# A change to a kernel

A Trainium2 kernel in raw Bass. Each change is traced through the code before it is run; then its result is given, and at the end why.

## The inputs

From the reference program:

~~~python
D_MODEL = 1024
BATCH = 1
SEQ = 512
DEPTH = 2
DEC_BATCH = 8
DEC_SEQ = 1
PAST_LEN = 1024
PAGE_SIZE = 128
N_MIXERS = 2
N_SWA_LAYERS = (DEPTH + 1) // 2
N_SSM_LAYERS = DEPTH // 2
HEAD_DIM = 64
N_HEADS = D_MODEL // HEAD_DIM
N_KV_HEADS = 4
GQA_GROUP = N_HEADS // N_KV_HEADS
WINDOW = 128
ATTN_BLOCK = WINDOW
CACHE_WIN = min(WINDOW, PAST_LEN)
PROMPT_WIN = min(WINDOW, SEQ)
SSM_GROUP = 16
N_SSM_GROUPS = D_MODEL // SSM_GROUP
SSM_STATE = 64
D_FF = 2816
CONV_W = 3
RMS_EPS = 1e-6
DT_MIN = 1e-3
DT_MAX = 1e-1
kernel_name = "swa_sink_s5_convffn_hybrid_step"
F32 = jnp.float32
~~~

The reference program's inputs, by name, type and shape:

~~~text
x_prompt: float32 [1, 512, 1024]
x_sample: float32 [8, 1, 1024]
cache_k: float32 [1, 8, 128, 4, 64]
cache_v: float32 [1, 8, 128, 4, 64]
state_ssm_re: float32 [1, 8, 64, 64]
state_ssm_im: float32 [1, 8, 64, 64]
state_conv: float32 [2, 8, 2, 5632]
norm_mix: float32 [2, 1024]
norm_ffn: float32 [2, 1024]
w_qkv: float32 [1, 1024, 1536]
w_o: float32 [1, 1024, 1024]
q_norm: float32 [1, 64]
k_norm: float32 [1, 64]
sinks: float32 [1, 16]
ssm_a_re: float32 [1, 64, 64]
ssm_a_im: float32 [1, 64, 64]
ssm_log_dt: float32 [1, 64]
ssm_b_re: float32 [1, 64, 64, 16]
ssm_b_im: float32 [1, 64, 64, 16]
ssm_c_re: float32 [1, 64, 16, 64]
ssm_c_im: float32 [1, 64, 16, 64]
ssm_d: float32 [1, 1024]
w_glu: float32 [1, 1024, 2048]
w_up: float32 [2, 1024, 5632]
conv_w: float32 [2, 3, 5632]
conv_b: float32 [2, 5632]
w_down: float32 [2, 2816, 1024]
~~~

## The kernel

This version passes the check below. Parts that the changes do not touch are left out, as marked.

~~~python
import math
from contextlib import ExitStack
import concourse.bass as bass
from concourse import mybir
ALU = mybir.AluOpType
ACT = mybir.ActivationFunctionType
AX = mybir.AxisListType
F32 = mybir.dt.float32
F32R = mybir.dt.float32r
BF16 = mybir.dt.bfloat16
P = 128
D, SEQ, NS = 1024, 512, 8
TOK = SEQ + NS
HALF = TOK // 2
KT = D // P
FF, F2 = 2816, 5632
NPAIR = FF // P // 2
HEADS, HD, KVH = 16, 64, 4
QK = (HEADS + KVH) // 2
NB = SEQ // P
GROUPS, GC, ST = 64, 16, 64
CH = 8
NC = SEQ // CH
GP = GROUPS // 2
JQ = 4
NJ = GP // JQ
# ... lines 27 to 31 left out
STAGES = [("qkv", "wqkv", 0, 12, KT), ("wo", "wo", 0, 8, KT)]
# ... lines 33 to 38 left out
BASE, _u = {}, 0
for _s in STAGES:
    BASE[_s[0]] = _u
    _u += _s[3]
ORDER = [s[0] for s in STAGES]
INFO = {s[0]: s for s in STAGES}
NORM_OF = {"qkv": 0, "up00": 1, "up10": 3}
# ... lines 46 to 52 left out
def qkv_tile(n, b):
    return 2 * n + b + (8 if isinstance(n, int) and n < 2 else -4)
def trunk_program(nc, i, o):
    with ExitStack() as ctx:
        sems = {}
        def sem(name):
            if name not in sems:
                sems[name] = ctx.enter_context(nc.semaphore(name))
            return sems[name]
        cur = [(nc.sbuf_base + 63) // 64 * 64]
        def place(name, cols, dt=F32, at=None):
            size = (cols * (2 if dt == BF16 else 4) + 31) // 32 * 32
            off = cur[0] if at is None else at
            if at is None:
                cur[0] += size
            t = nc.alloc_sbuf_tensor_at(name, [P, cols], dt, offset=off)
            return t, off
        x, _ = place("x", KT * TOK)
        w_raw, w_hi, w_lo, w_end = [], [], [], []
# ... lines 72 to 77 left out
        hx_lo, _ = place("hx_lo", KT * TOK, F32R)
        hid_hi, D0 = place("hid_hi", NPAIR * TOK, F32R)
        hid_lo, _ = place("hid_lo", NPAIR * TOK, F32R)
        op_hi, _ = place("op_hi", KT * TOK, F32R, at=D0)
        op_lo, _ = place("op_lo", KT * TOK, F32R, at=D0 + 4 * KT * TOK)
        D1 = cur[0]
        XW = NC + NS + 1
        UW = NC + 2 * NS
        YW = NC + NS
        cur[0] += 4 * (GROUPS * UW + 2 * GP * XW)
        qkvT, _ = place("qkvT", 12 * TOK, at=D1)
        vtok, _ = place("vtok", NB * 256, at=D1 + 48 * TOK)
        vc, _ = place("vc", NS * 256, at=D1 + 48 * TOK + 4096)
        kc, _ = place("kc", NS * 256, at=D0 + 8 * KT * TOK)
        new_rows, _ = place("new_rows", 512, at=D0 + 8 * KT * TOK + 8192)
        probs = [place(f"probs{b}", NB * 256, at=HX + 4096 * b)[0] for b in range(6)]
        probsT = [place(f"probsT{b}", 7 * P, at=HX + 24576 + 3584 * b)[0] for b in range(2)]
        mask, _ = place("mask", 256, at=HX + 31744)
        ksT, _ = place("ksT", NS * 2 * P, at=D0 + 25088)
        s_st, _ = place("s_st", P, at=D0 + 20864)
        s_pr, _ = place("s_pr", P, at=D0 + 21376)
        s_pT, _ = place("s_pT", P, at=D0 + 21888)
        q_new, _ = place("q_new", 8 * NS, at=HX + 32768)
        qn_sq, _ = place("qn_sq", 8 * NS, at=D0 + 22400)
        kp = [place("kp0", TOK, at=D0 + 8 * KT * TOK + 10240)[0]]
        k_rms = [place(f"k_rms{b}", TOK, at=D0 + 16384 + 2080 * b)[0] for b in range(2)]
        qn_rms, _ = place("qn_rms", 8 * NS, at=D0 + 20544)
        up_row = [place(f"up_row{b}", UCOL, at=D1 + 2112 * b)[0] for b in range(2)]
        conv = [place(f"conv{b}", TOK, at=D1 + 4224 + 2112 * b)[0] for b in range(2)]
        silu_g, _ = place("silu_g", TOK, at=D1 + 8448)
        hid, _ = place("hid", TOK, at=D1 + 10560)
        toep, _ = place("toep", CH * GROUPS * GC, at=D0)
# ... lines 110 to 113 left out
        wst, _ = place("wst", GP * 2 * P, at=HX)
        yc = [place(f"yc{b}", CH * P, at=HX + 4 * CH * P * b)[0] for b in range(2)]
        u_in, _ = place("u_in", GROUPS * UW, at=D1)
        xst, _ = place("xst", GP * 2 * XW, at=D1 + 4 * GROUPS * UW)
        hg, _ = place("hg", KT * TOK, at=D1 + 4 * GROUPS * UW)
        z_hi, _ = place("z_hi", KT * TOK, F32R, at=D1)
        z_lo, _ = place("z_lo", KT * TOK, F32R, at=D1 + 4 * GROUPS * UW)
        glu_in = [place(f"glu_in{b}", TOK, at=D0 + 2112 * b)[0] for b in range(2)]
        glu_out, _ = place("glu_out", TOK, at=D0 + 4224)
        ones, _ = place("ones", P)
        head_mean, _ = place("head_mean", P)
        q_rms, _ = place("q_rms", 8 * 2 * NB)
        nq_rms, _ = place("nq_rms", 8 * 2 * NB)
        kq_gain, _ = place("kq_gain", 1)
        ident, _ = place("ident", P)
        ident16, _ = place("ident16", P, BF16)
        masks, _ = place("masks", 1024, BF16)
        gains, _ = place("gains", 4 * KT)
        qk_gain, _ = place("qk_gain", 2)
        dskip, _ = place("dskip", GROUPS)
        step_sel, _ = place("step_sel", CH)
        rstd_u, _ = place("rstd_u", UW)
        sink, _ = place("sink", HEADS)
        nsink, _ = place("nsink", HEADS)
        sink_row, _ = place("sink_row", 1)
        nsink_row, _ = place("nsink_row", 1)
        eps, _ = place("eps", 1)
        soft, _ = place("soft", 6 * 12)
        s_soft, _ = place("s_soft", 8)
        sq = [place(f"sq{b}", TOK)[0] for b in range(2)]
        sqs, SQS = place("sqs", TOK)
        kp.append(place("kp1", TOK, at=SQS)[0])
        rstd, _ = place("rstd", TOK)
        cw, _ = place("cw", 44 * 3)
        cb, _ = place("cb", 44)
        cbuf, _ = place("cbuf", 2 * 44 * NS)
        pre, _ = place("pre", 44 * NS)
        crow, _ = place("crow", 44 * 10)
        h0, _ = place("h0", 2 * GP * NS)
        ah0, _ = place("ah0", 2 * GP * NS)
        x_fin, _ = place("x_fin", 2 * GP)
        mag8, _ = place("mag8", GP)
        rec, REC = place("rec", JQ * 2 * P)
        ptmp, _ = place("ptmp", 2 * JQ * 64)
        bb, BB = place("bb", 2 * GP * GC)
        cc, CC = place("cc", 2 * GP * GC)
        NL = 9
        pw, _ = place("pw", NL * 2 * 2 * GP)
        ccd, _ = place("ccd", 4 * JQ * 2 * 2 * GC, at=BB)
        rsb = [sq[1], sqs]
# ... lines 164 to 169 stand in the diff
        btmp, _ = place("btmp", 2 * GP * GC, at=D0 + 4096)
        assert cur[0] <= nc.sbuf_usable_end, (cur[0], nc.sbuf_usable_end)
        ps = ctx.enter_context(nc.psum_tensor("ps", [P, 8, 512], F32))
# ... lines 173 to 178 left out
        def tiles(t, k, n=1, w=TOK):
            return t[:, bass.ds(k * w, n * w)]
        def halves(ap):
            return ap.rearrange("p (h n) -> p h n", h=2)
        def acc(u):
# ... lines 184 to 190 stand in the diff
        hi_done, lo_done = sem("w_hi_done"), sem("w_lo_done")
        units_done, evac = sem("units_done"), sem("evac")
        sq_done, sqs_done = sem("sq_done"), sem("sqs_done")
        hx_hi_done, hx_ready = sem("hx_hi_done"), sem("hx_ready")
        stat_done, sd_done, rstd_done = sem("stat_done"), sem("sd_done"), sem("rstd_done")
# ... lines 196 to 208 left out
        def ccd_view(j):
            n = JQ * 2 * 2 * GC
            return ccd[:, (j % 4) * n:(j % 4 + 1) * n].rearrange("p (q r e c) -> p q r e c", q=JQ, r=2, e=2)
# ... lines 212 to 219 stand in the diff
        def out_bank(j):
            return 6 if j < 3 else 6 + j % 2
        def lowest(blk):
            return P if blk == 0 else 0
        def by_step(ap):
            return ap.rearrange("p (c s) -> p s c", s=CH)
        turned = ps[:, 6:8, 0:4 * YW].rearrange("p b (s n) -> p b s n", n=YW)[:, :, :, NS:YW]
# ... lines 227 to 243 stand in the diff
            def store(dst, src):
                sp.dma_start(dst, src).then_inc(out_done, 16)
# ... lines 246 to 274 left out
            sp.sem_inc(sem("attn_stored"), 1)
# ... lines 276 to 286 left out
                store(o["conv_rows"][layer], crow[:])
                store(o["conv_second"][layer], cbuf[:, 44 * NS:2 * 44 * NS])
# ... lines 289 to 299 stand in the diff
            sp.wait_ge(sem("g_out"), 16 * NJ)
            for j in range(NJ):
# ... lines 302 to 311 stand in the diff
                if j >= ROTS:
                    sp.wait_ge(sem("x_done"), j - ROTS + 1)
                for r in range(2):
                    sp.dma_start(rots[j % ROTS][r][:], e_scr[j][:, r * JQ * NC:(r + 1) * JQ * NC]
                                 ).then_inc(sem(f"e_in{j % ROTS}"), 16)
            def load_recs(j):
                if j >= 2:
                    sp.wait_ge(sem("y_mm"), j - 1)
# ... lines 320 to 325 stand in the diff
            load_rots(0)
            load_rots(1)
            load_recs(0)
            for h in range(2):
                sp.wait_ge(sem("rsb_full"), h + 1)
                sp.wait_ge(sem("toep_zeroed"), h + 1)
                for t in range(CH):
                    n, c = GC * (t + 1), CH * h + t
                    sp.dma_start(toep[0:n, c * 512:(c + 1) * 512],
                                 rsb[h][P - n:P, 0:512]).then_inc(sem(f"toep_in{h}"), 16)
# ... lines 336 to 345 left out
            sp.wait_ge(sem("x_fin_done"), NJ)
            sp.wait_ge(sem("v_used"), NJ)
# ... lines 348 to 350 left out
            sp.sem_inc(crow_out, 1)
# ... lines 352 to 357 left out
            for m in range(KT):
                sp.wait_ge(evac, BASE["dn11"] + m + 3)
# ... lines 360 to 362 left out
        def _(pool):
            pl = sem("pool_step")
            done = [0]
            def after(ins):
                done[0] += 1
                ins.then_inc(pl, 1)
                pool.wait_ge(pl, done[0])
# ... lines 370 to 437 left out
            for j in range(NJ):
                pool.wait_ge(sem("g_out"), 16 * NJ) if j == 0 else pool.wait_ge(sem("c_out"), 16 * j)
# ... lines 440 to 450 left out
            pool.wait_ge(sem("c_out"), 16 * NJ)
            for j in range(NJ):
                if j >= 2:
                    pool.wait_ge(sem(f"e_out{j % 2}"), 16 * (j // 2))
# ... lines 455 to 464 left out
                pool.dma_start(e_scr[j], e_t).then_inc(sem(f"e_out{j % 2}"), 16)
            def block_diagonals(j):
                d = ccd_view(j)
                if j >= 4:
                    pool.wait_ge(sem("resp_done"), j - 3)
                c4 = cc[:].rearrange("p (r q c) -> p q r c", r=2, q=GP)
                for e in range(2):
                    r = slice(64 * e, 64 * e + 64)
                    after(pool.tensor_copy(d[r, :, :, e, :], c4[r, JQ * j:JQ * (j + 1)]))
                pool.sem_inc(sem("ccd_done"), 1)
# ... lines 475 to 495 stand in the diff
                                   ALU.mult).then_inc(sem("u_ready_late"), 1)
            pool.memset(x4[:, :, :, NS:NS + 1], 0.0)
# ... lines 498 to 500 left out
            ins.then_inc(sem("x_seeded"), 1)
            f3 = x_fin[:].rearrange("p (q r) -> p q r", r=2)
            for j in range(NJ):
# ... lines 504 to 508 left out
                pool.wait_ge(sem("z_done"), j + 1)
# ... lines 510 to 515 left out
                tt(out[:, :, 1, :], t0, t1, ALU.add).then_inc(sem("x_done"), 1)
                pool.wait_ge(sem("x_done"), j + 1)
# ... lines 518 to 522 left out
        def _(act):
            def split(u, b, kt):
                act.wait_ge(w_in[b], 8 * (u - b) + 16)
                act.wait_ge(units_done, u + 1)
                act.activation(w_hi[b][:, 0:kt * P], w_raw[b][:, 0:kt * P], ACT.Copy).then_inc(hi_done, 1)
# ... lines 528 to 534 stand in the diff
                if n == 2:
                    g = gains[:, bass.ds(n * KT + k, 1)]
                    act.activation(hg[:, bass.ds(k * TOK, SEQ)].rearrange("p (s c) -> p s c", s=CH),
# ... lines 538 to 554 stand in the diff
                nxt = ORDER.index(name) + 1
                k_next = STAGES[nxt][4] if nxt < len(STAGES) else None
                def body(it, k):
                    for b in range(2):
                        u = BASE[name] + 2 * it + b
# ... lines 560 to 570 stand in the diff
                if first < n - 1:
                    with act.Fori(first, n - 1) as it:
                        body(it, kt)
# ... lines 574 to 583 left out
            def tile_square(u, n):
# ... lines 585 to 587 left out
                act.activation(sq[n % 2][:], tiles(qkvT, qkv_tile(u // 2, u % 2)),
                               ACT.Square).then_inc(sem("qk_sq"), 1)
            def keys_turned(r):
                act.wait_ge(sem("ks_turned"), r + 1)
                act.activation(ksT[:, r * 1024:(r + 1) * 1024].rearrange("p (b t) -> p b t", t=P)[:, :, 1:P],
                               ps[:, 4:6, :].rearrange("p b (m t) -> p (b m) t", t=P)[:, :, 1:P],
                               ACT.Copy).then_inc(sem("ksT_done"), 1)
            def query_sd(h):
                act.wait_ge(sem("qk_stat"), 2 + 4 * (h + 1))
                act.activation(q_rms[:, 32 * h:32 * h + 32], ps[:, 7 - h, 0:32], ACT.Sqrt,
                               bias=eps[:]).then_inc(sem("q_sd"), 1)
            def prepare(it, b, u):
# ... lines 600 to 610 left out
                elif u == 3:
                    for k in range(2):
                        act.wait_ge(sem("qk_stat"), k + 1)
                        act.activation(halves(k_rms[k][:]), misc[1 - k], ACT.Sqrt,
                                       bias=eps[:]).then_inc(sem("k_sd"), 1)
# ... lines 616 to 694 left out
            def ffn(layer, half):
                tb = 44 * layer
                hb = (2 * layer + half) * NPAIR
                def hid_hi_of(it):
                    act.wait_ge(hid_prod, hb + it + 1)
                    act.activation(tiles(hid_hi, it), hid[:], ACT.Copy).then_inc(hid_hi_done, 1)
                def up(it, b, u):
                    t = 2 * it + b + 22 * half
                    act.wait_ge(evac, u + 3)
                    act.activation(crow[:, bass.ds(t * 10, 10)], up_row[b][:, UCOL - 10:UCOL],
                                   ACT.Copy).then_inc(crow_done, 1)
                    if not (hb == 0 and isinstance(it, int) and it == 0):
                        act.wait_ge(hid_prod, hb + it)
                    act.activation(conv[b][:], up_row[b][:, 2:UCOL], ACT.Identity,
                                   scale=cw[:, bass.ds(t * 3 + 2, 1)],
                                   bias=cb[:, bass.ds(t, 1)]).then_inc(conv_first, 1)
# ... lines 711 to 722 left out
                stage(f"up{layer}{half}", up)
                hid_hi_of(NPAIR - 1)
                stage(f"dn{layer}{half}", residual(2) if (layer, half) == (0, 1) else (lambda it, b, u: None))
# ... lines 726 to 742 stand in the diff
                    act.wait_ge(sem("z_turned"), j)
                    act.activation(z_hi[:, c0:c0 + SEQ].rearrange("p (c b s) -> p b s c", b=2, s=CH // 2),
                                   turned, ACT.Copy)
# ... lines 746 to 751 stand in the diff
                for e in range(2):
                    ins = act.activation(
                        yc[j % 2][0:YW, :].rearrange("n (t q f c) -> n q t f c", t=CH, q=JQ, f=2)[:, :, :, e, :],
# ... lines 755 to 757 left out
            def glu(it, b, u):
                if b == 1:
                    act.wait_ge(units_done, u + 3)
                    act.wait_ge(evac, u + 2)
                    act.activation(halves(glu_in[1][:]), acc(1), ACT.Tanh, scale=0.5).then_inc(sem("tanh_done"), 1)
# ... lines 763 to 768 left out
        def _(dve):
            dv = sem("dve_step")
            done = [0]
            def after(ins):
                done[0] += 1
                ins.then_inc(dv, 1)
                dve.wait_ge(dv, done[0])
            def split(u, b, kt):
                dve.wait_ge(hi_done, u + 1)
                dve.tensor_tensor(w_lo[b][:, 0:kt * P], w_raw[b][:, 0:kt * P],
                                  w_hi[b][:, 0:kt * P].bitcast(F32), ALU.subtract).then_inc(lo_done, 1)
            def norm_in(n, k, b, first=False):
                dve.wait_ge(sq_done, n * KT + k + 1)
                if first:
                    dve.tensor_copy(sqs[:], sq[b][:]).then_inc(sqs_done, 1)
                else:
                    dve.wait_ge(sqs_done, n * KT + k)
                    dve.tensor_tensor(sqs[:], sqs[:], sq[b][:], ALU.add).then_inc(sqs_done, 1)
# ... lines 787 to 791 left out
            def norm_rstd(n):
                dve.wait_ge(sd_done, n + 1)
                dve.reciprocal(rstd[:], sq[0][:]).then_inc(rstd_done, 1)
                dve.wait_ge(rstd_done, n + 1)
            def stage(name, take, work=None):
                n = INFO[name][3] // 2
                kt = INFO[name][4]
                nxt = ORDER.index(name) + 1
                k_next = STAGES[nxt][4] if nxt < len(STAGES) else None
                def body(it, k):
                    for b in range(2):
                        u = BASE[name] + 2 * it + b
                        waits_norm = name in NORM_OF and isinstance(it, int) and it == 0 and b == 0
                        if waits_norm:
                            if name != "qkv":
                                split(u + 2, b, k)
# ... lines 808 to 817 stand in the diff
                if first < n - 1:
                    with dve.Fori(first, n - 1) as it:
                        body(it, kt)
                body(n - 1, k_next)
            dve.memset(eps[:], EPS).then_inc(sem("eps_set"), 1)
# ... lines 823 to 825 left out
            dve.sem_inc(lo_done, 2)
            dve.sem_inc(evac, 2)
# ... lines 828 to 952 left out
            def qkv(it, b, u):
# ... lines 954 to 959 left out
            def masked(j, half):
                dve.wait_ge(sem(f"scored{half}"), j + 1)
                for e in range(2):
                    a = 2 * j + e
                    for blk in (2 * half, 2 * half + 1):
                        lo, c0 = lowest(blk), (blk % 2) * 256
# ... lines 966 to 1048 left out
            def ffn(layer, half):
# ... lines 1050 to 1062 left out
                def take(it, b, u):
# ... lines 1064 to 1068 left out
                    tt(halves(up_row[b][:, 2:UCOL]), acc(b), halves(rstd[:]), ALU.mult).then_inc(evac, 1)
                def work(it, b, u):
# ... lines 1071 to 1075 left out
                    stt(c[:, 0:SEQ], up_row[b][:, 0:SEQ], cw[:, bass.ds(t * 3, 1)], c[:, 0:SEQ],
                        ALU.mult, ALU.add).then_inc(conv_part, 1)
                    tt(c[:, SEQ:TOK], c[:, SEQ:TOK], pre[:, bass.ds(t * NS, NS)], ALU.add)
                    dve.wait_ge(conv_part, n + 1)
                    stt(c[:, 0:SEQ], up_row[b][:, 1:1 + SEQ], cw[:, bass.ds(t * 3 + 1, 1)], c[:, 0:SEQ],
                        ALU.mult, ALU.add).then_inc(conv_done, 1)
# ... lines 1082 to 1092 left out
                residual(f"dn{layer}{half}", 2 if (layer, half) == (0, 1) else None)
            residual("wo", 1)
# ... lines 1095 to 1142 stand in the diff
                c0 = j * TOK
                in_steps = "p (c b s) -> p b s c"
                tt(z_lo[:, c0:c0 + SEQ].rearrange(in_steps, b=2, s=CH // 2), turned,
                   z_hi[:, c0:c0 + SEQ].bitcast(F32).rearrange(in_steps, b=2, s=CH // 2), ALU.subtract)
                tt(z_lo[:, c0 + SEQ:c0 + TOK], ps[:, 6, 0:NS],
                   z_hi[:, c0 + SEQ:c0 + TOK].bitcast(F32), ALU.subtract).then_inc(op_ready, 1)
            a4 = ah0[:].rearrange("p (r q n) -> p r q n", r=2, q=GP)
            for j in range(NJ):
# ... lines 1151 to 1163 left out
                for ri in range(2):
                    ins = tt(a4[:, ri, JQ * j:JQ * (j + 1), :], v[ri][:, :, NC:NC + NS],
                             a4[:, ri, JQ * j:JQ * (j + 1), :], ALU.add)
# ... lines 1167 to 1182 stand in the diff
            for j in range(NJ - 3, NJ):
                z_part(j)
            def glu(it, b, u):
                dve.wait_ge(units_done, u + 3)
                if b == 0:
                    dve.tensor_copy(halves(glu_in[0][:]), acc(0)).then_inc(evac, 1)
                    dve.wait_ge(evac, u + 3)
                else:
                    dve.wait_ge(sem("tanh_done"), it + 1)
                    stt(glu_out[:], glu_in[1][:], 1.0, glu_in[0][:], ALU.add, ALU.mult).then_inc(evac, 1)
                    dve.wait_ge(evac, u + 3)
                    stt(tiles(x, it), glu_out[:], 0.5, tiles(x, it), ALU.mult, ALU.add).then_inc(sem("glu_done"), 1)
# ... lines 1195 to 1200 left out
        def _(pe):
            def unit(stage, n, b, hi, lo, kwait=None):
                kt = INFO[stage][4]
                u = BASE[stage] + 2 * n + b
                pe.wait_ge(lo_done, u + 3)
                pe.wait_ge(evac, u + 1)
                for k in range(kt):
# ... lines 1208 to 1210 left out
                    for h in range(2):
                        c0 = k * TOK + h * HALF
                        xh, xl = hi[:, c0:c0 + HALF], lo[:, c0:c0 + HALF]
                        out = ps[:, 2 * b + h, 0:HALF]
                        pe.matmul(out, wh, xh, start=(k == 0), stop=False)
# ... lines 1216 to 1221 stand in the diff
                    ins = pe.matmul(stat_at(n)[:, h], ones[:], sqs[:, h * HALF:(h + 1) * HALF],
                                    start=True, stop=True)
                ins.then_inc(stat_done, 1)
            def stage(name, hi, lo, ready):
# ... lines 1226 to 1234 left out
            pe.sem_inc(units_done, 2)
            def key_stat(k):
# ... lines 1237 to 1239 left out
                else:
                    pe.wait_ge(sd_done, 1)
# ... lines 1242 to 1245 left out
            def query_stat(t):
# ... lines 1247 to 1252 left out
                for blk in range(NB):
                    c0 = (t % 4) * 8 + 2 * blk
# ... lines 1255 to 1260 left out
            def values_turn():
# ... lines 1262 to 1264 left out
                for blk in range(NB):
                    for v in range(2):
                        c0 = (blk % 2) * 256 + v * P
# ... lines 1268 to 1274 left out
            def keys_turn(r):
# ... lines 1276 to 1280 left out
                for m in range(8):
                    c0 = (8 * r + m) * P
# ... lines 1283 to 1330 left out
            for n in range(NS):
                for p in range(2):
                    for e in range(2):
                        r = slice(64 * e, 64 * e + 64)
                        c0 = n * 8 + p * 4
# ... lines 1336 to 1345 left out
            def sample_values():
# ... lines 1347 to 1349 left out
                for n in range(NS):
                    for p in range(2):
                        for e in range(2):
                            c0 = n * HEADS + p * 8 + e * 4
# ... lines 1354 to 1359 left out
            def turn(a):
# ... lines 1361 to 1365 left out
                for blk in range(NB):
                    for prev in ((0,) if blk == 0 else (1, 0)):
                        slot = 2 * blk - prev
                        c0 = blk * 256 + (0 if prev else P)
# ... lines 1370 to 1404 left out
            stage("wo", op_hi, op_lo, (op_ready, 1))
            stage("up00", hx_hi, hx_lo, (hx_ready, KT))
# ... lines 1407 to 1440 stand in the diff
                    gp = JQ * j + q
                    for ri in range(2):
                        for e in range(2):
                            g = 2 * gp + e
                            c0 = (gp * 2 + ri) * P + 64 * e
                            ins = pe.matmul(ps[64 * e:64 * e + 64, 2 * (j % 2) + ri, q * 72:(q + 1) * 72],
                                            wst[:, c0:c0 + 64], u_in[:, g * UW + NS:(g + 1) * UW],
# ... lines 1448 to 1459 stand in the diff
                    pe.wait_ge(sem("yc_done"), j)
                c5 = recs[j % 2][:].rearrange("p (q r n) -> p q r n", q=JQ, r=2)
                t3 = toep[:].rearrange("p (h t g c) -> p h t g c", h=2, t=CH, c=GC)
                def y_out(q, e):
                    return ps[0:YW, 4 + e, q * P:(q + 1) * P]
                for q in range(JQ):
                    for e in range(2):
# ... lines 1467 to 1472 stand in the diff
                        for e in range(2):
                            r = slice(64 * e, 64 * e + 64)
                            ins = pe.matmul(y_out(q, e), xst[r, c0:c0 + YW], c5[r, q, ri, :], start=False,
                                            stop=(ri == 1), skip_group_check=True)
                ins.then_inc(sem("y_mm"), 1)
            def turn_outputs(j):
                pe.wait_ge(sem("yc_done"), j + 1)
                if j >= 1:
                    pe.wait_ge(op_ready, 9 + j)
                for t in range(CH):
# ... lines 1483 to 1492 stand in the diff
                if 2 <= j < NJ + 2:
                    outputs(j - 2)
            stage("glu", z_hi, z_lo, (op_ready, 9))
# ... lines 1496 to 1499 left out
def kernel(**inputs):
# ... lines 1501 to 1531 left out
    d["dskip"] = np.tile(a["ssm_d"][0].reshape(GROUPS, GC).T, (CH, 1))
# ... lines 1533 to 1551 left out
    arrays, ins, res = {}, {}, {}
# ... lines 1553 to 1555 left out
        ins[name] = nc.dram_tensor(f"in_{name}", v.shape, _mybir.dt.from_np(v.dtype), kind="ExternalInput").ap()
# ... lines 1557 to 1572 left out
~~~

## The check

Each version is built for the chip and then run in the instruction-level simulator with its race detector on. The run must end, and the outputs must be finite and agree with the reference within bounds. A version can fail by a data race, a semaphore race, a deadlock, NaN or inf, wrong values, a read of memory that it has not written, or a refusal by the build. The simulator fills memory that was never written with NaN and refuses most reads of bytes that still belong to an earlier tile.

## Change 1, to the kernel above

~~~diff
--- before.py
+++ after.py
@@ -164,6 +164,10 @@
         skip_d, _ = place("skip_d", GROUPS * GC, at=REC)
         vrot = [place(f"vrot{b}", JQ * NC, at=REC + 1024 * b)[0] for b in range(2)]
         vtmp = [place(f"vtmp{b}", JQ * NC, at=REC + 2048 + 1024 * b)[0] for b in range(2)]
+        sel_w = ptmp[:, 0:240]
+        rstd2 = sq[0][:, 0:UW]
+        resp_t = rstd[:, 0:512]
+        decay = [sq[0][:, 0:JQ * NC], rstd[:, 0:JQ * NC]]
         zst = [place(f"zst{b}", 2 * JQ * NC, at=CC + 2048 * b)[0] for b in range(2)]
         prm, _ = place("prm", 16 * GP, at=D0 + 8192)
         braw, _ = place("braw", 2 * GP * GC, at=D0)
@@ -184,7 +188,7 @@
             return ps[:, 2 * u:2 * u + 2, 0:HALF]
         misc = [ps[:, 4:6, 0:HALF], ps[:, 6:8, 0:HALF]]
         def stat_at(n):
-            return acc(0) if n == 2 else misc[0]
+            return misc[0]
         def turn_bank(j):
             return 2 if j % 2 else 4
         w_in = [sem("w_in0"), sem("w_in1")]
@@ -212,8 +216,10 @@
         h3 = h_scr.rearrange("(g c) t -> c g t", c=GC)
         def gather(eng, k, s):
             dst = u_in[GC * s:GC * (s + 1), :].rearrange("p (g c) -> p g c", g=GROUPS)
-            eng.dma_start(dst[:, CH * k:CH * (k + 1), NS:NS + NC],
-                          h3[:, CH * k:CH * (k + 1), s * NC:(s + 1) * NC]).then_inc(sem("u_in"), 16)
+            return eng.dma_start(dst[:, CH * k:CH * (k + 1), NS:NS + NC],
+                                 h3[:, CH * k:CH * (k + 1), s * NC:(s + 1) * NC])
+        SPG = 5
+        BOTH = 6
         def soft_of(a):
             s = soft[:, 12 * (a % 6):12 * (a % 6) + 12]
             return s[:, 0:4], s[:, 4:8], s[:, 8:12]
@@ -227,17 +233,19 @@
         block = ctx.enter_context(nc.Block())
         @block.sync
         def _(sp):
+            def load_tile(stage, n, b):
+                name, w, row, _, kt = INFO[stage]
+                u = BASE[stage] + 2 * n + b
+                sp.wait_ge(lo_done, u + 1)
+                if stage == "qkv":
+                    at = qkv_tile(n, b)
+                else:
+                    at = row + 2 * n + b
+                src = i[w][bass.ds(at, 1)].rearrange("o p c -> (o p) c")
+                sp.dma_start(w_raw[b][:, 0:kt * P], src).then_inc(w_in[b], 16)
             def load_unit(stage, n):
-                name, w, row, _, kt = INFO[stage]
                 for b in range(2):
-                    u = BASE[stage] + 2 * n + b
-                    sp.wait_ge(lo_done, u + 1)
-                    if stage == "qkv":
-                        at = qkv_tile(n, b)
-                    else:
-                        at = row + 2 * n + b
-                    src = i[w][bass.ds(at, 1)].rearrange("o p c -> (o p) c")
-                    sp.dma_start(w_raw[b][:, 0:kt * P], src).then_inc(w_in[b], 16)
+                    load_tile(stage, n, b)
             def load_stage(stage, first=0):
                 with sp.Fori(first, INFO[stage][3] // 2) as n:
                     load_unit(stage, n)
@@ -289,11 +297,8 @@
             u3 = u_in[:].rearrange("p (g c) -> p g c", g=GROUPS)
             def u_tile(k):
                 sp.wait_ge(sem(f"h_out{k % 2}"), 16 * (k // 2 + 1))
-                for s in range(CH // 2):
-                    gather(sp, k, s)
-                g = slice(CH * k, CH * (k + 1))
-                sp.dma_start(u3[0:GC, g, 0:NS], h3[:, g, SEQ:TOK]).then_inc(sem("u_in"), 16)
-                sp.dma_start(u3[P - GC:P, g, NS + NC:UW], h3[:, g, SEQ:TOK]).then_inc(sem("u_in"), 16)
+                for s in range(SPG):
+                    gather(sp, k, s).then_inc(sem("u_in"), 16)
             load_unit("dn01", 0)
             load_unit("dn01", 1)
             sp.wait_ge(units_done, BASE["dn01"] + 2)
@@ -302,10 +307,10 @@
                 sp.dma_start(wst[:, j * 1024:(j + 1) * 1024], g_scr[j]).then_inc(sem("g_in"), 16)
             sp.wait_ge(sem("u_zeroed"), 1)
             for k in range(KT):
-                if k % 2 == 0:
-                    load_unit(*(("dn01", 2 + k // 2) if k < 4 else ("glu", k // 2 - 2)))
                 sp.wait_ge(sem("h_done"), k + 1)
                 sp.dma_start(h_scr[k * P:(k + 1) * P, :], tiles(hg, k)).then_inc(sem(f"h_out{k % 2}"), 16)
+                if k < 6:
+                    load_tile(*(("dn01", 2 + k // 2) if k < 4 else ("glu", 0)), k % 2)
                 if k >= 1:
                     u_tile(k - 1)
             def load_rots(j):
@@ -320,6 +325,7 @@
                 sp.dma_start(recs[j % 2][:], c_scr[j]).then_inc(sem(f"c_in{j % 2}"), 16)
             u_tile(KT - 1)
             sp.wait_ge(units_done, BASE["glu"] + 2)
+            load_unit("glu", 1)
             sp.wait_ge(sem("c_out"), 16 * NJ)
             for b in range(2):
                 sp.wait_ge(sem(f"e_out{b}"), 16 * NJ // 2)
@@ -475,21 +481,35 @@
             after(pool.memset(ccd[:], 0.0))
             for j in range(4):
                 block_diagonals(j)
+            after(pool.memset(sel_w, 0.0))
+            pool.memset(sel_w[:, 112:112 + GC], 1.0 / D).then_inc(sem("sel_made"), 1)
             pool.wait_ge(hid_ready, 2 * NPAIR)
             pool.wait_ge(crow_done, 44)
             u3 = u_in[:].rearrange("p (g c) -> p g c", g=GROUPS)
             pool.memset(u3[:, :, 0:NS], 0.0)
             pool.memset(u3[:, :, NS + NC:UW], 0.0).then_inc(sem("u_zeroed"), 1)
+            def u_tile(k):
+                pool.wait_ge(sem(f"h_out{k % 2}"), 16 * (k // 2 + 1))
+                for s in range(SPG, CH):
+                    gather(pool, k, s).then_inc(sem("u_in_late"), 16)
+                g = slice(CH * k, CH * (k + 1))
+                pool.dma_start(u3[0:GC, g, 0:NS], h3[:, g, SEQ:TOK]).then_inc(sem("u_in_late"), 16)
+                pool.dma_start(u3[P - GC:P, g, NS + NC:UW], h3[:, g, SEQ:TOK]).then_inc(sem("u_in_late"), 16)
+            for k in range(KT - 1):
+                u_tile(k)
             pool.wait_ge(units_done, BASE["glu"] + 2)
             for h in range(2):
                 pool.memset(toep[:, h * CH * 512:(h + 1) * CH * 512], 0.0).then_inc(sem("toep_zeroed"), 1)
+                if h == 0:
+                    u_tile(KT - 1)
                 for j in (4 + 2 * h, 5 + 2 * h):
                     block_diagonals(j)
             x4 = xst[:].rearrange("p (q r c) -> p q r c", q=GP, r=2)
             for b in range(2):
                 pool.wait_ge(sem(f"h_out{b}"), 8 * KT)
             pool.wait_ge(sem("rstd_u_done"), 1)
-            pool.wait_ge(sem("u_in"), 16 * (CH + 2) * KT)
+            pool.wait_ge(sem("u_in"), 16 * SPG * KT)
+            pool.wait_ge(sem("u_in_late"), 16 * (CH + 2 - SPG) * KT)
             for k in range(KT // 2, KT):
                 v = u3[:, CH * k:CH * (k + 1), :]
                 pool.tensor_tensor(v, v, rstd_u[:].rearrange("p (o c) -> p o c", o=1).to_broadcast([P, CH, UW]),
@@ -528,7 +548,8 @@
             def norm_in(n, k, b, slots=2):
                 if not (n == 0 and isinstance(k, int) and k < 2):
                     act.wait_ge(sqs_done, n * KT + k + 1 - slots)
-                act.activation(sq[b][:], tiles(x, k), ACT.Square).then_inc(sq_done, 1)
+                if n != 2:
+                    act.activation(sq[b][:], tiles(x, k), ACT.Square).then_inc(sq_done, 1)
                 if n in HX_NORM:
                     act.activation(tiles(hx_hi, k), tiles(x, k), ACT.Copy,
                                    scale=gains[:, bass.ds(n * KT + k, 1)]).then_inc(hx_hi_done, 1)
@@ -538,17 +559,13 @@
                                    by_step(x[:, bass.ds(k * TOK, SEQ)]), ACT.Copy, scale=g)
                     act.activation(hg[:, bass.ds(k * TOK + SEQ, NS)], x[:, bass.ds(k * TOK + SEQ, NS)],
                                    ACT.Copy, scale=g).then_inc(sem("h_done"), 1)
-                    if k == 0:
-                        act.wait_ge(sem("u_zeroed"), 1)
-                    else:
-                        gather_half(k - 1)
-            def gather_half(k):
-                act.wait_ge(sem(f"h_out{k % 2}"), 16 * (k // 2 + 1))
-                for s in range(CH // 2, CH):
-                    gather(act, k, s)
+                    act.activation(sq[b][:], tiles(x, k), ACT.Square).then_inc(sq_done, 1)
             def norm_sd(n):
                 act.wait_ge(stat_done, n + 1)
-                act.activation(halves(sq[0][:]), stat_at(n), ACT.Sqrt, bias=eps[:]).then_inc(sd_done, 1)
+                if n == 2:
+                    act.activation(rstd2, ps[:, 0, 0:UW], ACT.Sqrt, bias=eps[:]).then_inc(sd_done, 1)
+                else:
+                    act.activation(halves(sq[0][:]), stat_at(n), ACT.Sqrt, bias=eps[:]).then_inc(sd_done, 1)
             def stage(name, work, last_k=None):
                 n = INFO[name][3] // 2
                 kt = INFO[name][4]
@@ -560,11 +577,13 @@
                         waits_norm = name in NORM_OF and isinstance(it, int) and it == 0 and b == 0
                         if waits_norm and name == "qkv":
                             norm_sd(0)
-                        if k:
+                        if k and name != "dn01":
                             split(u + 2, b, k)
                         if waits_norm and name != "qkv":
                             norm_sd(NORM_OF[name])
                         work(it, b, u)
+                        if k and name == "dn01":
+                            split(u + 2, b, k)
                 first = n - 1 if name in ("qkv", "dn01") else 1 if name[:2] == "up" else 0
                 for it in range(first):
                     body(it, kt)
@@ -726,17 +745,35 @@
             stage("wo", residual(1))
             ffn(0, 0)
             ffn(0, 1)
+            def weights_out(j):
+                act.wait_ge(sem("g_turned"), j + 1)
+                n = 1 if j < BOTH else 2
+                act.activation(wst[:, j * 1024:j * 1024 + n * 512].rearrange("p (b n) -> p b n", b=n),
+                               ps[:, turn_bank(j):turn_bank(j) + n, :], ACT.Copy).then_inc(sem("wst_act"), 1)
+            def responses_out(h):
+                act.wait_ge(sem("resp_done"), 4 * h + 4)
+                if h == 1:
+                    act.wait_ge(sem("resp_turned"), 1)
+                act.activation(resp_t, ps[:, 6, :], ACT.Copy).then_inc(sem("resp_out"), 1)
+            def decays(j):
+                b = j % 2
+                if j < 2:
+                    act.wait_ge(sem("decay_zeroed"), b + 1)
+                else:
+                    act.wait_ge(sem("z_done"), j - 1)
+                act.activation(decay[b].rearrange("p (q c) -> p q c", q=JQ)[:, :, 1:NC],
+                               mag8[:, JQ * j:JQ * (j + 1)].rearrange("p (q o) -> p q o", o=1).to_broadcast(
+                                   [P, JQ, NC - 1]), ACT.Copy).then_inc(sem("decay_made"), 1)
             for j in range(NJ):
-                act.wait_ge(sem("resp_done"), j + 1)
-                act.activation(wst[:, j * 1024:j * 1024 + 512], ps[:, turn_bank(j), :],
-                               ACT.Copy).then_inc(sem("wst_act"), 1)
-                if j == 0:
+                weights_out(j)
+                if j == 1:
                     norm_sd(2)
-                if j == 1:
-                    gather_half(KT - 1)
-                if j % 4 == 3:
-                    h = j // 4
-                    act.activation(rsb[h][:, 0:512], ps[:, 6 + h, :], ACT.Copy).then_inc(sem("rsb_done"), 1)
+                if j == 3:
+                    responses_out(0)
+                if j == BOTH - 1:
+                    decays(0)
+            responses_out(1)
+            decays(1)
             for j in range(NJ + 1):
                 if j >= 1:
                     c0 = (j - 1) * TOK
@@ -746,6 +783,8 @@
                     act.activation(z_hi[:, c0 + SEQ:c0 + TOK], ps[:, 6, 0:NS], ACT.Copy).then_inc(sem("z_hi"), 1)
                 if j == NJ:
                     break
+                if j + 2 < NJ:
+                    decays(j + 2)
                 act.wait_ge(sem("y_mm"), j + 1)
                 if j >= 2:
                     act.wait_ge(sem("z_turned"), j - 1)
@@ -808,10 +847,12 @@
                             norm_rstd(NORM_OF[name])
                         if take:
                             take(it, b, u)
-                        if k and (not waits_norm or name == "qkv"):
+                        if k and (not waits_norm or name == "qkv") and name != "dn01":
                             split(u + 2, b, k)
                         if work:
                             work(it, b, u)
+                        if k and name == "dn01":
+                            split(u + 2, b, k)
                 first = n - 1 if name == "qkv" else 1 if name[:2] == "up" or name in PREPARES else 0
                 for it in range(first):
                     body(it, kt)
@@ -1095,48 +1136,43 @@
             ffn(0, 0)
             ffn(0, 1)
             dve.wait_ge(late_in, 32)
-            sel = rstd_u[:, NS:NS + NC]
             u3 = u_in[:].rearrange("p (g c) -> p g c", g=GROUPS)
             def scale_u(k):
                 v = u3[:, CH * k:CH * (k + 1), :]
                 tt(v, v, rstd_u[:].rearrange("p (o c) -> p o c", o=1).to_broadcast([P, CH, UW]),
                    ALU.mult).then_inc(sem("u_ready"), 1)
-            for j in range(NJ):
-                dve.wait_ge(sem("resp_done"), j + 1)
+            def weights_out(j):
+                dve.wait_ge(sem("g_turned"), j + 1)
                 dve.tensor_copy(wst[:, j * 1024 + 512:(j + 1) * 1024],
                                 ps[:, turn_bank(j) + 1, :]).then_inc(sem("wst_dve"), 1)
-                if j < 4:
+            def responses_out(h):
+                dve.wait_ge(sem("resp_turned"), h + 1)
+                dve.wait_ge(sem("skip_made"), 1)
+                if h == 1:
+                    dve.wait_ge(stat_done, 3)
+                tt(rsb[h][:, 0:512], ps[:, 7, :], skip_d[:, h * 512:(h + 1) * 512],
+                   ALU.add).then_inc(sem("rsb_full"), 1)
+            for b in range(2):
+                dve.wait_ge(sem(f"e_out{b}"), 16 * NJ // 2)
+            tt(skip_d[:].rearrange("p (g c) -> p g c", c=GC),
+               dskip[:].rearrange("p (g o) -> p g o", o=1).to_broadcast([P, GROUPS, GC]),
+               ident[:, P - GC:P].rearrange("p (o c) -> p o c", o=1).to_broadcast([P, GROUPS, GC]),
+               ALU.mult).then_inc(sem("skip_made"), 1)
+            for j in range(BOTH):
+                weights_out(j)
+                if j == 2:
                     dve.wait_ge(sd_done, 3)
-                    q = slice(j * TOK // 4, (j + 1) * TOK // 4)
-                    ins = dve.reciprocal(rstd[:, q], sq[0][:, q])
-                    if j == 3:
-                        ins.then_inc(rstd_done, 1)
-                        dve.wait_ge(rstd_done, 3)
+                    dve.reciprocal(rstd_u[:], rstd2).then_inc(rstd_done, 1)
+                    dve.wait_ge(rstd_done, 3)
+                    dve.sem_inc(sem("rstd_u_done"), 1)
+                    dve.memset(decay[0].rearrange("p (q c) -> p q c", q=JQ)[:, :, 0:1], 0.0
+                               ).then_inc(sem("decay_zeroed"), 1)
                 if j == 4:
-                    dve.tensor_copy(rstd_u[:, 0:NS], rstd[:, SEQ:TOK])
-                    dve.tensor_copy(rstd_u[:, NS + NC:UW], rstd[:, SEQ:TOK])
-                    picked = ptmp[:].rearrange("p (c s) -> p c s", s=CH)
-                    after(tt(picked, rstd[:, 0:SEQ].rearrange("p (c s) -> p c s", s=CH),
-                             step_sel[:].rearrange("p (o s) -> p o s", o=1).to_broadcast([P, NC, CH]), ALU.mult))
-                    dve.tensor_reduce(sel, picked, AX.X, ALU.add).then_inc(sem("rstd_u_done"), 1)
-                    dve.wait_ge(sem("rstd_u_done"), 1)
-                if j >= 5:
-                    dve.wait_ge(sem("u_in"), 16 * (CH + 2) * KT)
-                    scale_u(j - 5)
-                if j == 1:
-                    for b in range(2):
-                        dve.wait_ge(sem(f"e_out{b}"), 16 * NJ // 2)
-                    tt(skip_d[:].rearrange("p (g c) -> p g c", c=GC),
-                       dskip[:].rearrange("p (g o) -> p g o", o=1).to_broadcast([P, GROUPS, GC]),
-                       ident[:, P - GC:P].rearrange("p (o c) -> p o c", o=1).to_broadcast([P, GROUPS, GC]),
-                       ALU.mult).then_inc(sem("skip_made"), 1)
-                if j % 4 == 3:
-                    h = j // 4
-                    dve.wait_ge(sem("rsb_done"), h + 1)
-                    dve.wait_ge(sem("skip_made"), 1)
-                    tt(rsb[h][:, 0:512], rsb[h][:, 0:512], skip_d[:, h * 512:(h + 1) * 512],
-                       ALU.add).then_inc(sem("rsb_full"), 1)
-            dve.wait_ge(sem("rsb_full"), 2)
+                    responses_out(0)
+            dve.wait_ge(sem("u_in"), 16 * SPG * KT)
+            dve.wait_ge(sem("u_in_late"), 16 * (CH + 2 - SPG) * KT)
+            scale_u(0)
+            scale_u(1)
             def z_part(j):
                 dve.wait_ge(sem("z_hi"), j + 1)
                 dve.wait_ge(sem("x_fin_done"), j + 1)
@@ -1167,16 +1203,17 @@
                 ins.then_inc(sem("v_used"), 1)
                 if j >= 2:
                     dve.wait_ge(sem("x_done"), j - 1)
+                dve.wait_ge(sem("decay_made"), j + 1)
                 for ri in range(2):
-                    for q in range(JQ):
-                        at = (ri * JQ + q) * NC
-                        ins = dve.tensor_tensor_scan(
-                            zst[b][:, at:at + NC],
-                            mag8[:, JQ * j + q:JQ * j + q + 1].to_broadcast([P, NC]),
-                            vrot[ri][:, q * NC:(q + 1) * NC], 0.0, ALU.mult, ALU.add)
+                    ins = dve.tensor_tensor_scan(zst[b][:, ri * JQ * NC:(ri + 1) * JQ * NC], decay[b],
+                                                 vrot[ri][:], 0.0, ALU.mult, ALU.add)
                 ins.then_inc(sem("z_done"), 1)
                 dve.wait_ge(sem("z_done"), j + 1)
                 if j == 0:
+                    scale_u(2)
+                    responses_out(1)
+                    dve.memset(decay[1].rearrange("p (q c) -> p q c", q=JQ)[:, :, 0:1], 0.0
+                               ).then_inc(sem("decay_zeroed"), 1)
                     scale_u(3)
                 if j >= 3:
                     z_part(j - 3)
@@ -1216,6 +1253,16 @@
                         pe.matmul(out, wh, xl, start=False, stop=False)
                         ins = pe.matmul(out, wl, xh, start=False, stop=(k == kt - 1))
                 ins.then_inc(units_done, 1)
+            def step_stat():
+                pe.wait_ge(sqs_done, KT * 3)
+                pe.wait_ge(sem("sel_made"), 1)
+                for c0 in (0, NS + NC):
+                    pe.matmul(ps[:, 0, c0:c0 + NS], ones[:], sqs[:, SEQ:TOK], start=True, stop=True)
+                for t in range(CH):
+                    at = (CH - 1 - t) * GC
+                    ins = pe.matmul(ps[:, 0, NS:NS + NC], sel_w[:, at:at + P], by_step(sqs[:, 0:SEQ])[:, t],
+                                    start=(t == 0), stop=(t == CH - 1))
+                ins.then_inc(stat_done, 1)
             def norm_stat(n):
                 pe.wait_ge(sqs_done, KT * (n + 1))
                 for h in range(2):
@@ -1407,34 +1454,48 @@
             stage("dn00", hid_hi, hid_lo, (hid_ready, 0))
             stage("up01", hx_hi, hx_lo, None)
             stage("dn01", hid_hi, hid_lo, (hid_ready, NPAIR))
-            for j in range(NJ):
-                g4 = wst[:, j * 1024:(j + 1) * 1024].rearrange("p (q r n) -> p q r n", q=JQ, r=2)
-                if j == 0:
-                    pe.wait_ge(sem("g_in"), 16 * NJ)
-                pe.wait_ge(sem("ccd_done"), j + 1)
+            def tables(j):
+                return wst[:, j * 1024:(j + 1) * 1024].rearrange("p (q r n) -> p q r n", q=JQ, r=2)
+            def turn_tables(j):
+                g4 = tables(j)
                 if j == 1:
                     pe.wait_ge(evac, BASE["glu"] + 2)
-                if j == 2:
-                    norm_stat(2)
                 if j >= 2:
                     pe.wait_ge(sem("wst_act"), j - 1)
-                    pe.wait_ge(sem("wst_dve"), j - 1)
+                    pe.wait_ge(sem("wst_dve"), min(j - 1, BOTH))
                 for q in range(JQ):
-                    gp = JQ * j + q
-                    c0 = (gp % 16) * 2 * GC
-                    for ri in range(2):
-                        pe.matmul(ps[:, 6 + gp // 16, c0:c0 + 2 * GC], g4[:, q, ri, :],
-                                  ccd_view(j)[:, q, ri], start=(ri == 0), stop=(ri == 1))
                     for ri in range(2):
                         m = 2 * q + ri
                         ins = pe.transpose(ps[:, turn_bank(j) + m // 4, (m % 4) * P:(m % 4) * P + P],
                                            g4[:, q, ri, :], ident[:])
+                ins.then_inc(sem("g_turned"), 1)
+            def responses(j):
+                g4 = tables(j)
+                if j == 0:
+                    pe.wait_ge(sem("g_in"), 16 * NJ)
+                pe.wait_ge(sem("ccd_done"), j + 1)
+                if j == 4:
+                    pe.wait_ge(sem("resp_out"), 1)
+                for ri in range(2):
+                    for q in range(JQ):
+                        ins = pe.matmul(ps[32 * q:32 * q + 32, 6, (j % 4) * P:(j % 4) * P + P],
+                                        ccd_view(j)[:, q, ri].rearrange("p e c -> p (e c)"), g4[:, q, ri, :],
+                                        start=(ri == 0), stop=(ri == 1), skip_group_check=True)
                 ins.then_inc(sem("resp_done"), 1)
+            def turn_responses(h):
+                pe.wait_ge(sem("resp_out"), h + 1)
+                if h == 1:
+                    pe.wait_ge(sem("rsb_full"), 1)
+                for m in range(4):
+                    ins = pe.transpose(ps[:, 7, m * P:(m + 1) * P], resp_t[:, m * P:(m + 1) * P], ident[:])
+                ins.then_inc(sem("resp_turned"), 1)
             def states_in(j):
                 if j < KT // 2:
                     pe.wait_ge(sem("u_ready"), j + 1)
                 else:
                     pe.wait_ge(sem("u_ready_late"), j + 1 - KT // 2)
+                pe.wait_ge(sem("wst_act"), 1 if j == 0 else NJ)
+                pe.wait_ge(sem("wst_dve"), 1 if j == 0 else BOTH)
                 if j >= 2:
                     pe.wait_ge(sem("v_used"), j - 1)
                 for q in range(JQ):
@@ -1448,12 +1509,8 @@
                                             start=True, stop=True)
                 ins.then_inc(sem("v_done"), 1)
             def outputs(j):
-                pe.wait_ge(sem(f"c_in{j % 2}"), 16 * (j // 2 + 1))
-                pe.wait_ge(sem("x_done"), j + 1)
                 if j == 0:
                     pe.wait_ge(sem("toep_in0"), 16 * CH)
-                    pe.wait_ge(sem("x_seeded"), 1)
-                    pe.wait_ge(sem("rsb_done"), 2)
                 if j == NJ // 2:
                     pe.wait_ge(sem("toep_in1"), 16 * CH)
                 if j >= 1:
@@ -1467,6 +1524,10 @@
                         g = 2 * (JQ * j + q) + e
                         pe.matmul(y_out(q, e), u_in[:, g * UW:g * UW + YW], t3[:, g // 32, :, g % 32, :],
                                   start=(q == 0), stop=False, skip_group_check=True)
+                pe.wait_ge(sem(f"c_in{j % 2}"), 16 * (j // 2 + 1))
+                pe.wait_ge(sem("x_done"), j + 1)
+                if j == 0:
+                    pe.wait_ge(sem("x_seeded"), 1)
                 for q in range(JQ):
                     for ri in range(2):
                         c0 = ((JQ * j + q) * 2 + ri) * XW
@@ -1483,10 +1544,19 @@
                     ins = pe.transpose(ps[:, 6 + t // 4, (t % 4) * YW:(t % 4 + 1) * YW],
                                        yc[j % 2][0:YW, t * P:(t + 1) * P], ident[0:YW, 0:YW])
                 ins.then_inc(sem("z_turned"), 1)
-            pe.wait_ge(sem("wst_act"), NJ)
-            pe.wait_ge(sem("wst_dve"), NJ)
+            for j in range(NJ):
+                responses(j)
+                turn_tables(j)
+                if j == 1:
+                    step_stat()
+                if j == 4:
+                    turn_responses(0)
+                if j == BOTH - 1:
+                    states_in(0)
+            states_in(1)
+            turn_responses(1)
             for j in range(NJ + 3):
-                if j < NJ:
+                if 2 <= j < NJ:
                     states_in(j)
                 if j >= 3:
                     turn_outputs(j - 3)
~~~

### Trace

1. Hunks, in order.
- Aliases: `sel_w` on `ptmp`, `rstd2` and `decay[0]` on `sq[0]`, `resp_t` and `decay[1]` on `rstd`.
- `stat_at` is now always `misc[0]`. `gather` returns its DMA. `SPG = 5`, `BOTH = 6`.
- SP: `load_tile` is split out; `u_tile` issues 5 gathers; weight loads are re-timed.
- Pool: builds `sel_w`; issues 3 gathers plus 2 edge DMAs per tile on `u_in_late`.
- ACT: no gathers; `norm_sd(2)` reads bank 0; `weights_out`, `responses_out` and `decays` are added. dn01 splits move after `work` on ACT and DVE.
- DVE: only six `weights_out`; `responses_out(1)` and `scale_u(2)`, `scale_u(3)` move inside the z loop at `j == 0`; each scan covers 256 columns.
- PE: `step_stat`, `responses` in 32-row strips of bank 6, `turn_responses` into bank 7, and `states_in(0)` inside the table loop.

2. Does `step_stat` put each step on the right partitions? For step t, `at = (7-t)*16`. The nonzero columns 112..127 of `sel_w` give output rows 16t..16t+15, as `gather` places step s at `GC * s`. At t=0 the last column is 112+128 = 240, the width of `sel_w`. Columns 0:8, 8:72 and 72:80 make UW = 80. A later `start=True` clears bits, not data, so the edge columns survive. Bank 0 is free, since `turn_tables(1)` has waited on `evac`.

3. `sel_w` readiness: the zeroing has `after`, and the second memset raises `sel_made`, on which PE waits. Pool's later `rstd_u_done` wait follows the PE reads through `stat_done`, `sd_done` and `rstd_done`.

4. Responses: `ps[32*q:32*q+32, 6, ...]` takes four starts, one per quadrant, then four accumulations. The Trainium skill says a first matmul clears bits per bank and written quadrant, so the strips do not clear each other. Round 4 reuses bank 6 after `resp_out` 1.

5. Bank 7: the second turn waits `rsb_full` 1. Could `turn_outputs(0)` overwrite bank 7 before DVE's `responses_out(1)` reads it? It runs at PE j=3, after `states_in(3)`, which waits `u_ready` 4. That comes from `scale_u(3)`, issued after `responses_out(1)` on the strictly FIFO Vector queue. Ordered.

6. Deadlock trial. PE j=5 runs `states_in(0)` and needs `u_ready` 1. DVE needs `weights_out(5)`, satisfied by `turn_tables(5)`, then 16*5*8 = 640 on `u_in` and 16*5*8 = 640 on `u_in_late`. Pool's last tile is issued after the first toep memset, with no PE wait beyond `glu` base + 2. ACT's `decays(1)` waits `decay_zeroed` 2, given by DVE at j=0; that needs `resp_turned` 2, then `resp_out` 2, issued by ACT before `decays(1)`. No cycle in the printed waits.

7. `decay[0]`: DVE reads `rstd2`, waits `rstd_done`, zeroes column 0 of each 64-column group and raises `decay_zeroed`; ACT then fills columns 1..63. `decay[1]`: zeroed after `resp_turned` 2, so PE has finished with `resp_t`. Rewrites for j+2 wait `z_done` j+1. The zero column resets the state at each q, so one scan of 256 equals four of 64.

8. Removed waits: the old DVE loop waited `resp_done` up to 8 before the z loop, and waited `rsb_full` 2. The new loop ends at `g_turned` 6. What rested on these? `zst[b]` is placed at `CC + 2048*b`, and `cc` has 2*32*16 = 1024 columns, or 4096 bytes. `zst[0]` has 512 columns, 2048 bytes: exactly the r=0 half of `cc`.

9. Who still reads `cc`? Pool's `block_diagonals(j)` copies `c4[r, JQ*j:JQ*(j+1)]`. Rounds 6 and 7 read r=0, q 24..31, which are columns 384..511. Those lie inside `zst[0]`, whose first scan (ri=0) writes columns 0..255 and second (ri=1) 256..511.

10. Is DVE's scan at j=0 ordered after Pool rounds 6 and 7? Its inputs are `states_in(0)`, issued after `responses(5)` (`ccd_done` 6), and `decay_made` 1, issued on ACT after `weights_out(5)` (`g_turned` 6). `u_ready` rests on DMAs that Pool issues before `block_diagonals(4)`. The rotation loads come through SP after `c_out` and `e_out`, with no `ccd_done` or `resp_done` 7 or 8. Nothing printed carries rounds 6 and 7 to DVE. Pool reaches them after the second toep memset, so the read and the write are concurrent in order. Before the change, `resp_done` 8 implied `ccd_done` 8 and closed this pair. Lines 1151 to 1163 are left out; a needed wait there is not assumed.

11. The dropped `rsb_full` 2 guarded another alias. `skip_d` at REC has 1024 columns; `vrot` covers columns 0..511 and `vtmp` columns 512..1023. `responses_out(1)` now reads `skip_d[:, 512:1024]` after the j=0 rotation. `vrot` must be written before the scan, but only hits columns of half 0, already used. If the hidden rotation uses `vtmp` as its scratch, as its name says, half 1 of the skip term is corrupted. The `vtmp` writes are in left-out lines.

12. Remaining places. `rsb[1]` is `sqs`: the write waits `stat_done` 3, closing it against `step_stat`. `states_in(1)` writes banks 2 and 3 after `wst_act` 8, which follows ACT's read of round 7. `outputs` drops `rsb_done`; its banks 4 and 5 were last read under `wst_act` 8 and `wst_dve` 6, both already waited for. Tile loads: k=0..3 load dn01 iterations 2 and 3, k=4,5 load glu 0, and glu 1 follows.

13. Weighing: two faults come from pulling the z loop ahead of the table rounds. The unordered pair on `cc`/`zst[0]` exists on every schedule and is met in the z loop's first trip, while the run is under way. The `skip_d` corruption would be met only later in that trip, when `responses_out(1)` reads `skip_d` after the scans. The forecast is a data race between Pool's late `block_diagonals` reads and DVE's first scan.

Verdict before the run: it fails with a data race (chance of passing: 6 in 100).

### Result

The version failed with a data race.

~~~text
RaceCondition: Single-core race (core 0)
WRITE(zst0_161) without proper synchronization with prior op READ(cc_153) which is Pool instruction #809, but this WRITE is only synchronized with Pool instructions through #807.
Prior Instruction I-1996 :  PL TensorCopy wait:S[resp_done]>=3 out=[dt.float32@ccd_155_set+512:[[1024, 64], [32, 8], [1, 16]]] in=[dt.float32@cc_153_set+384:[[1024, 64], [16, 4], [512, 2], [1, 16]]]  update:S[pool_step]++1
Current Instruction I-4460 : DVE TensorScalarPtr out=[dt.float32@zst0_161_set+256:[[512, 128], [1, 256]]] in=[dt.float32@sq0_136_set:[[520, 128], [1, 256]], 0, dt.float32@vrot1_158_set:[[256, 128], [1, 256]]] op0=AluOpType.mult reverse0=False op1=AluOpType.add reverse1=False apply_transpose=False is_tensor_scalar_addr=False is_scalar_tensor_tensor=True is_tensor_tensor_scan=True negate_second_output=False  update:S[z_done]++1
~~~

## Trying a fix

Steps 9 and 10 found it: Pool #809 reads `cc` from 384 (round 6), while DVE, synchronized through #807, writes `zst0` from 256. The scan needs `ccd_done` 8 behind it. Moving `responses_out(1)` forward supplies that through `resp_turned` 2 and also mends step 11's likely `skip_d` overwrite.

~~~diff
--- before.py
+++ after.py
@@ -1174,4 +1174,6 @@
             scale_u(0)
             scale_u(1)
+            responses_out(1)
+            dve.wait_ge(sem("rsb_full"), 2)
             def z_part(j):
                 dve.wait_ge(sem("z_hi"), j + 1)
@@ -1212,5 +1214,4 @@
                 if j == 0:
                     scale_u(2)
-                    responses_out(1)
                     dve.memset(decay[1].rearrange("p (q c) -> p q c", q=JQ)[:, :, 0:1], 0.0
                                ).then_inc(sem("decay_zeroed"), 1)
~~~

`resp_turned` 2 follows `resp_out` 2, `resp_done` 8 and `ccd_done` 8, so both halves of `cc` are read before any scan. `rsb_full` 2 puts the `skip_d` reads before the z loop. The new risk is deadlock, but PE's `states_in(1)` needs only `u_ready` 2, raised earlier, and ACT's `responses_out(1)` precedes `decays(1)`. No count changes. What remains is a hidden alias behind left-out lines, so passing is likely but not sure. Chance of passing: 80 in 100.

The patched version passed the check.

The run confirms that the race is gone and that the reordering does not deadlock (not run on a chip). The patch cures it, giving up the overlap of DVE's first z trip with the last table rounds. A wait for `ccd_done` 8 before the scans would do for `cc` alone. "`states_in(1)` needs only `u_ready` 2" is false: it also waits `wst_act` 8 and `wst_dve` 6. The `skip_d` half rests on left-out lines; no run tested it alone.

## Why change 1 failed

The deciding rule, that a write must be ordered after an earlier read of the same bytes, comes from the message; the Trainium skill likewise says that engines run in parallel and that unsynchronised access to the same memory is a real hazard. Before the change, DVE's loop waited `resp_done` to 8 and PE waited on `ccd_done` in every round, so all eight rounds had been read before any scan. After the change nothing orders the reads of rounds 6 and 7 before the first trip's second scan, so a chip could read scan results as `cc` and build wrong responses (not run).

The trace in hindsight. The forecast was right. Step 10 decided it, and steps 8 and 9 gave the overlap; the message shows the first copy of round 6. Step 1 is false where it lists `scale_u(3)` among the calls that "move inside the z loop": that line already stood there under `if j == 0`; only `scale_u(2)` and `responses_out(1)` move in. Step 13 is false where it names "DVE's first scan": by step 9's columns and by the message, the write is the second scan (ri=1) of the first trip. In step 2, 240 is where the slice of `sel_w` ends; its last column is 239. Steps 10 and 11 touch left-out lines; the result settles step 10's doubt. Step 11's second fault, the `skip_d` half under `vtmp`, was shown by no run. The patched version is not exposed to it in the z loop, since both halves are read before the first trip.

To carry over. When a loop is moved ahead of the last rounds of the loop before it, list every buffer placed over another, and check that each early write is still ordered after the last read of its bytes, directly or through a chain of waits, and not only after the rounds that it consumes.
